# A change to a kernel

A Trainium2 kernel in raw Bass. Each change is traced through the code before it is run; then its result is given, and at the end why.

## The inputs

From the reference program:

~~~python
D_MODEL = 1024
BATCH = 1
SEQ = 1024
DEPTH = 1
DEC_BATCH = 8
DEC_SEQ = 1
PAST_LEN = 8192
PAGE_SIZE = 128
N_MEM = 256
D_MIX = D_MODEL
D_CONV = D_MIX // 2
D_GLA = D_MIX - D_CONV
CONV_W = 31
GLA_HEADS = 4
GLA_DK = D_GLA // 2 // GLA_HEADS
GLA_DV = D_GLA // GLA_HEADS
GLA_RANK = 16
GLA_TAU = 16.0
GLA_CHUNK = 16
XA_HEADS = 4
XA_HD = D_MODEL // XA_HEADS
D_FF = 4 * D_MODEL
EPS = 1e-6
D_IN = 2 * D_CONV + 2 * GLA_HEADS * GLA_DK + GLA_HEADS * GLA_DV + D_GLA + GLA_RANK
kernel_name = 'hybrid_conformer_gla_xattn_decoder_step'
_drawn_inputs = setup_inputs
def setup_inputs(seed: int = 0) -> dict:
    key = jax.random.key(seed)
    ks = jax.random.split(key, 32)
    f32 = jnp.float32
    def nrm(k, shape, scale):
        return scale * jax.random.normal(k, shape, f32)
    return {
        'x_prompt': nrm(ks[0], (BATCH, SEQ, D_MODEL), 1.0),
        'x_sample': nrm(ks[1], (DEC_BATCH, DEC_SEQ, D_MODEL), 1.0),
        'cache_conv': nrm(ks[2], (DEPTH, DEC_BATCH, CONV_W - 1, D_CONV), 0.5),
        'state_gla': nrm(ks[3], (DEPTH, DEC_BATCH, GLA_HEADS, GLA_DK, GLA_DV), 1.0),
        'cache_mem_k': nrm(ks[4], (DEPTH, DEC_BATCH, N_MEM, XA_HEADS, XA_HD), 1.0),
        'cache_mem_v': nrm(ks[5], (DEPTH, DEC_BATCH, N_MEM, XA_HEADS, XA_HD), 1.0),
        'mem_prompt': nrm(ks[6], (BATCH, N_MEM, D_MODEL), 1.0),
        'norm_mix_g': 1.0 + nrm(ks[7], (DEPTH, D_MODEL), 0.02),
        'w_in': nrm(ks[8], (DEPTH, D_MODEL, D_IN), D_MODEL ** -0.5),
        'w_alpha': nrm(ks[9], (DEPTH, GLA_RANK, GLA_HEADS * GLA_DK), GLA_RANK ** -0.5),
        'b_alpha': nrm(ks[10], (DEPTH, GLA_HEADS * GLA_DK), 0.1),
        'w_dw': nrm(ks[11], (DEPTH, CONV_W, D_CONV), CONV_W ** -0.5),
        'b_dw': nrm(ks[12], (DEPTH, D_CONV), 0.02),
        'conv_ln_g': 1.0 + nrm(ks[13], (DEPTH, D_CONV), 0.02),
        'conv_ln_b': nrm(ks[14], (DEPTH, D_CONV), 0.02),
        'gla_norm_g': 1.0 + nrm(ks[15], (DEPTH, GLA_DV), 0.02),
        'w_out': nrm(ks[16], (DEPTH, D_MIX, D_MODEL), D_MIX ** -0.5),
        'norm_xa_g': 1.0 + nrm(ks[17], (DEPTH, D_MODEL), 0.02),
        'mem_norm_g': 1.0 + nrm(ks[18], (DEPTH, D_MODEL), 0.02),
        'w_xq': nrm(ks[19], (DEPTH, D_MODEL, D_MODEL), D_MODEL ** -0.5),
        'w_xk': nrm(ks[20], (DEPTH, D_MODEL, D_MODEL), D_MODEL ** -0.5),
        'w_xv': nrm(ks[21], (DEPTH, D_MODEL, D_MODEL), D_MODEL ** -0.5),
        'w_xo': nrm(ks[22], (DEPTH, D_MODEL, D_MODEL), D_MODEL ** -0.5),
        'norm_ffn_g': 1.0 + nrm(ks[23], (DEPTH, D_MODEL), 0.02),
        'w_up': nrm(ks[24], (DEPTH, D_MODEL, D_FF), D_MODEL ** -0.5),
        'w_down': nrm(ks[25], (DEPTH, D_FF, D_MODEL), D_FF ** -0.5),
        'final_g': 1.0 + nrm(ks[26], (D_MODEL,), 0.02),
    }
def setup_inputs(seed=0):
    import zlib
    import numpy as np
    out = dict(_drawn_inputs(seed))
    spreads = {}
    factors = {'b_dw': 3.599,
     'conv_ln_g': 5.849,
     'conv_ln_b': 7.665,
     'gla_norm_g': 6.857,
     'norm_xa_g': 8.0,
     'mem_norm_g': 2.897,
     'norm_ffn_g': 3.363,
     'final_g': 2.745}
    for name, (base, spread) in spreads.items():
        noise = np.random.default_rng([zlib.crc32(name.encode()), seed]).standard_normal(out[name].shape)
        drawn = base * np.exp(spread * noise) if base else spread * noise
        out[name] = __import__('jax').numpy.asarray(drawn.astype(out[name].dtype))
    for name, factor in factors.items():
        out[name] = (out[name] * factor).astype(out[name].dtype)
    return out
~~~

## The kernel

This version passes the check below. Parts that the changes do not touch are left out, as marked.

~~~python
from contextlib import ExitStack
import concourse.bass as bass
from concourse import mybir
F32 = mybir.dt.float32
F32R = mybir.dt.float32r
I8 = mybir.dt.int8
ALU = mybir.AluOpType
ACT = mybir.ActivationFunctionType
AX = mybir.AxisListType.X
P = 128
D = 1024
KT = D // P
SEQ = 1024
NS = 8
T = NS + SEQ
NB = 3
CB = T // NB
MEM = 256
EPS = 1e-6
DC = 512
CT = DC // P
CW = 31
H = 4
DK = 64
DV = 128
RANK = 16
TAU = 16.0
C = 128
NC_ = SEQ // C
# ... lines 30 to 61 left out
MISC = {name: n for n, name in enumerate(
    [name for p in range(T_OUT) for b in range(NB) for name in SLOTS.get((p, b), ()) if name[0] != "v"]
    + [("kt", g) for g in range(4)] + [("sum", r, pair) for r in range(2) for pair in range(2)] + [("smp", 0)]
    + [("sum", 2, pair) for pair in range(2)] + [("smp_turn", 0)] + [("sum", 3, pair) for pair in range(2)] + [("smp_sum", 0)])}
# ... lines 66 to 68 left out
for _h in range(H):
# ... lines 70 to 81 left out
NPAR = P_WDW + CT * CW
def build(nc, a, o):
    names = ExitStack()
    with names:
        base = (nc.sbuf_base + 31) // 32 * 32
        def at(name, offset, shape, dt=F32):
            return nc.alloc_sbuf_tensor_at(name, shape, dt, offset=base + offset)
        def sem(name):
            return names.enter_context(nc.semaphore(name))
        SPLIT = KT * 2 * T * 4
        a_op = at("a_op", 0, [P, KT, 2, T], F32R)
# ... lines 93 to 101 left out
        k_raw = at("k_raw", o1, [P, 2, MEM])
        v_raw = at("v_raw", o1 + 2 * MEM * 4, [P, 2, MEM])
# ... lines 104 to 109 left out
        ones = at("ones", o1 + 512, [P, P])
        par = at("par", o1 + 1024, [P, NPAR])
        o2 = o1 + 1024 + (NPAR * 4 + 31) // 32 * 32
        mask = at("mask", o2, [P, len(LEVELS) + 1, P], I8)
        o2 += 1024
        walpha = at("walpha", o2, [P, 2 * P])
        walpha_mask = at("o_strip", o2 - 1024, [P, P])
        o2 += 1024
        small = at("small", o2, [P, 192])
        o2 += 768
        m_rstd = at("m_rstd", o2, [P, MEM])
        o2 += MEM * 4
        o1 = (o2 + 31) // 32 * 32
# ... lines 123 to 130 left out
        o_r = o_v + NC_ * DC * 4
        o_sm = o_r + H * T * 4
# ... lines 133 to 138 left out
        v_tok = at("v_tok", o_v, [P, NC_, DC])
        r_t = at("r_t", o_u, [P, H, CW - 1 + SEQ])
# ... lines 141 to 147 left out
        m_op = at("m_op", o_v, [P, KT, 2, MEM], F32R)
        m_raw = at("m_raw", o_r, [P, KT, MEM])
        mvt = at("mvt", o_r + 2 * T * 4, [P, 2, 2, MEM])
        m_out = at("m_out", o_r + 3 * T * 4, [P, 2, 2, MEM])
        msq = at("msq", o_z, [P, KT, MEM])
        smp_prod = rstd[:, 0:NS * CW]
        v_feat = [conv_in[:, 0, 0:T], conv_in[:, 1, 0:T]]
        ln_sum = rstd[:, :]
        ln_sq = [tmp[:, 0, :], conv_in[:, 3, 0:T], tmp[:, 0, :]]
        sc_t = at("sc_t", o_r, [P, 2, NC_, 2, C])
# ... lines 158 to 164 stand in the diff
        o_strip = walpha_mask
        o_sample = small[:, 160:192]
        sample_norm = small[:, 80:112]
        vb = [acc[:, 0:NS * DV], at("vb1", o_cs, [P, NS * DV])]
        ox = o1 + SPLIT
        k_op = at("k_op", ox, [P, 2, 2, 2, MEM], F32R)
        v_op = at("v_op", ox + 8192, [P, 2, 2, 2, MEM], F32R)
        ex = at("ex", ox + 16384, [P, NC_, MEM])
        ex_smp = at("ex_smp", ox + 24576, [P, H, MEM])
        qzs = at("qzs", ox + 28672, [P, 2, 2, NS, 33])
        assert 28672 + 2 * 2 * NS * 33 * 4 <= KT * T * 4
        cache_a = [at(f"cache_a{i}", (4 + 2 * i) * 2 * T * 4, [P, NS, 2 * MEM]) for i in range(2)]
        cache_b = [at(f"cache_b{i}", o1 + 16384 * i, [P, NS, 2 * MEM]) for i in range(4)]
# ... lines 178 to 181 left out
        PS = [names.enter_context(nc.psum_tensor(f"ps{i}", [P, NB, 512], F32)) for i in range(2)]
# ... lines 183 to 247 left out
        state_ready = sem("state_ready")
        gla_out = sem("gla_out")
# ... lines 250 to 252 left out
        v_spilled = sem("v_spilled")
        v_broadcast = sem("v_broadcast")
        sample_kv = sem("sample_kv")
        sample_state = sem("sample_state")
        sample_out_read = sem("sample_out_read")
        sample_squared = sem("sample_squared")
# ... lines 259 to 264 stand in the diff
        x_reloaded = [sem("x_reloaded0"), sem("x_reloaded1"), sem("x_reloaded2")]
        x_spilled = sem("x_spilled")
        q_block_done = sem("q_block_done")
        q_evicted = sem("q_evicted")
        q_high = sem("q_high")
        q_low = sem("q_low")
# ... lines 271 to 308 left out
        def pcols(i):
            return PS[i][:, :, 0:CB]
        def prompt(t2):
            return t2[:, :, NS:T]
        NR = NC_ // 2
        def round_cols(t3, r, par_):
            return t3[:, :, NS + 2 * C * r:NS + 2 * C * (r + 1)].rearrange("p (a b) n -> p a b n", b=2)[:, :, par_, :]
        def by_head(v):
            return v.rearrange("p (h s) -> p h s", h=H)
        def bank_of(t):
            return t % 2 if t <= T_XQ else 0 if t < T_XO else (t + 1) % 2
        def pt_cols(h, part):
            return a_op[:, 2 * h:2 * h + 2, part, NS + 512:NS + 1024]
# ... lines 322 to 345 left out
        def kv_pair(g):
            return PS[0][:, g % NB, :].rearrange("p (a n) -> p a n", a=2)
# ... lines 348 to 357 left out
        END_BANK = PS[bank_of(N_T - 1)]
        END_RSTD = PS[1 - (bank_of(N_T - 1))]
        root = small[:, 0:6]
        go_bank = [[PS[1][:, 0, :], PS[1][:, 1, :]], [PS[1][:, 2, :], PS[0][:, 2, :]]]
# ... lines 362 to 366 left out
        def _(sp):
# ... lines 368 to 381 left out
            def key_cache(h):
                return a["cache_k"][:, :, 2 * h * MEM:2 * (h + 1) * MEM].rearrange("s p n -> p s n")
# ... lines 384 to 393 left out
            for t in range(4, T_XO + 3):
# ... lines 395 to 416 left out
                if t == T_OUT + 2:
                    sp.wait_ge(v_spilled, 16)
                    wait_full(sp, ("unit", N_UNITS - 1, 1))
                    for pair in range(2):
                        for par_ in range(2):
                            h = 2 * pair + par_
                            sp.dma_start(vb[pair][DK * par_:DK * (par_ + 1), :].rearrange("p (s v) -> p s v", s=NS),
                                         v_spill[:, h * DV:(h + 1) * DV].unsqueeze(0).broadcast_to([DK, NS, DV])
# ... lines 425 to 431 stand in the diff
                    sp.wait_ge(sample_state, 2)
                    sp.dma_start(o["gla_s"], st_smp.rearrange("p a (s v) -> p a s v", s=NS)).then_inc(gla_states_stored, 16)
                    sp.wait_ge(gla_gated, H)
                    sp.dma_start(x_res[:, 2:KT, :], a["x"][:, 2:KT, :]).then_inc(x_res_loaded[1], 16)
                if T_OUT + 3 <= t < T_XQ + 3:
# ... lines 437 to 449 left out
                for h in range(1, H):
# ... lines 451 to 487 left out
        def _(gp):
# ... lines 489 to 495 left out
            link(gp.memset(ones[:, :], 1.0))
            link(gp.affine_select(out=ident[:, :], in_=ident[:, :], compare_op=ALU.not_equal, fill=1.0,
# ... lines 498 to 500 left out
            def masks():
# ... lines 502 to 504 left out
                link(gp.affine_select(out=even, in_=even, compare_op=ALU.is_equal, fill=0.0,
                                      base=0, pattern=[[-2, C // 2], [0, 1]], channel_multiplier=1))
                for l, s in enumerate(LEVELS):
                    even, odd = even_odd(mask[:, l + 1, :], s)
                    link(gp.memset(even, 0))
                    nb = C // (2 * s)
                    link(gp.affine_select(out=odd, in_=odd, compare_op=ALU.is_ge, fill=0.0,
                                          base=0, pattern=[[-2 * s, nb], [0, s]], channel_multiplier=1))
                    link(gp.affine_select(out=odd, in_=odd, compare_op=ALU.is_ge, fill=0.0,
# ... lines 514 to 522 left out
            def decay_tree():
                gp.wait_ge(a_ready, 1)
                for s in LEVELS:
# ... lines 526 to 530 left out
                    if s < C // 2:
                        o_ = 2 * SEQ - 2 * SEQ // s
                        dst = a_products[:, o_:o_ + SEQ // s].rearrange("p (a n) -> p a n", a=2)
                    else:
                        dst = small[:, 0:16].rearrange("p (a c) -> p a c", a=2)
                    link(gp.tensor_tensor(dst, v[:, :, :, 0], v[:, :, :, 1], ALU.mult))
                gp.engine_nop().then_inc(tree_ready, 1)
            def lo(t, slot):
# ... lines 539 to 543 left out
                for k in (0, KT // 2):
                    part = slice(k, k + KT // 2)
                    src = raw(t)[:, part, :] if isinstance(t, int) else w_raw[:, slot, part, :]
                    gp.tensor_tensor(split(t, slot)[:, 1, part, :], src,
                                     split(t, slot)[:, 0, part, :].bitcast(F32), ALU.subtract).then_inc(w_low_done, 1)
# ... lines 549 to 576 left out
            for par_ in range(2):
                rows = slice(DK * par_, DK * (par_ + 1))
# ... lines 579 to 587 left out
            for m in range(CT):
                gp.wait_ge(operand_high, 16 + m + 1)
                gp.tensor_tensor(a_op[:, m, 1, :], conv_y[:, m, :], a_op[:, m, 0, :].bitcast(F32), ALU.subtract).then_inc(conv_low, 1)
# ... lines 591 to 605 left out
        def _(act):
# ... lines 607 to 612 left out
            def w_high(t, slot, count=None):
# ... lines 614 to 625 left out
                act.activation(split(t, slot)[:, 0, :, :], src, ACT.Copy).then_inc(w_high_done, 1)
# ... lines 627 to 648 left out
            def mem_root():
                act.wait_ge(sums_ready, 1)
                act.activation(m_rstd[:, :], M[0][:, 0:MEM], ACT.Sqrt, bias=small[:, 128:129], scale=1.0 / D).then_inc(sums_read, 1)
# ... lines 652 to 666 left out
            def norm_x():
                act.wait_ge(sums_ready, 1 + NB)
                act.activation(cols(rstd[:, :]), pcols(1), ACT.Ln, bias=small[:, 128:129], scale=1.0 / D).then_inc(sums_read, NB)
                act.wait_ge(sums_read, 1 + NB)
                act.activation(pcols(1), cols(rstd[:, :]), ACT.Exp, scale=-0.5).then_inc(rstd_ready, 1)
            def x_high(k):
# ... lines 673 to 675 left out
                act.activation(a_op[:, k, 0, :], x_in[:, k, :], ACT.Copy).then_inc(operand_high, 1)
            def read(name, src, dst, **kw):
                bank, b, _ = misc(name)
                wait_full(act, name)
                act.activation(dst, src(bank), ACT.Copy, **kw).then_inc(misc_free[b], 1)
# ... lines 681 to 717 left out
            def evict(i, b):
# ... lines 719 to 723 left out
                if 0 <= ic < 8 and ic % 2 == 0:
                    m = ic // 2
                    if b == 0:
# ... lines 727 to 729 left out
                        act.activation(conv_smp[:, m, :, CW - 1], bank[:, 0:NS], ACT.Copy).then_inc(sample_value_read, 1)
                        act.activation(conv_in[:, m, CW - 1:CW - 1 + CB - NS], bank[:, NS:CB], ACT.Copy).then_inc(signal, 1)
                    else:
                        c0 = CW - 1 - NS + b * CB
                        act.activation(conv_in[:, m, c0:c0 + CB], bank, ACT.Copy).then_inc(signal, 1)
# ... lines 735 to 739 left out
                elif i == I_A:
                    act.activation(a_lr[:, cols_], bank, ACT.Copy).then_inc(signal, 1)
                elif i < I_Q:
                    if i == I_K and b == 0:
                        act.wait_ge(operand_low, 16)
                    act.activation(k_t[:, i - I_K, cols_], bank, ACT.Copy).then_inc(signal, 1)
                elif i < I_V:
                    act.activation(q_t[:, i - I_Q, cols_], bank, ACT.Copy, scale=DK ** -0.5).then_inc(signal, 1)
                elif i < I_R:
# ... lines 749 to 754 left out
                    act.activation(v_feat[m % 2][:, cols_], bank, ACT.Copy).then_inc(signal, 1)
# ... lines 756 to 771 left out
            def v_read(m, g):
# ... lines 773 to 775 left out
                if g < 2:
                    src = PS[1][:, 2, :].rearrange("p (c n) -> p c n", c=4)
                    dst = v_tok[:, 4 * g:4 * g + 4, m * P:(m + 1) * P]
                else:
                    src = PS[1][0:NS, 2, 0:P]
                    dst = v_smp[:, m * P:(m + 1) * P]
                act.activation(dst, src, ACT.Copy).then_inc(v_read_done, 1)
            def q_copy(u):
# ... lines 784 to 792 left out
                for par_ in range(2):
                    rows = slice(DK * par_, DK * (par_ + 1))
                    dst = qz[pair][rows, :].rearrange("p (c a n s) -> p c a n s", c=NC_, a=2, s=s_)[:, :, par_, :, :]
                    src = even_odd(q_t[rows, pair, NS:T], s_)[0 if l == 0 else 1].rearrange("p (c n) s -> p c n s", c=NC_)
                    act.activation(dst, src, ACT.Copy).then_inc(q_copied, 1)
            def block_select(u):
                l, pair, s = unit(u)
                for g in range(2):
# ... lines 801 to 804 left out
                    for n_ in range(C // (2 * s)):
                        rows = slice(2 * s * n_, 2 * s * n_ + s)
                        ins = act.activation(dst[rows, :, n_, 1, :], src[rows, :, n_, :], ACT.Copy)
                        if n_ == C // (2 * s) - 1:
# ... lines 809 to 815 left out
            def key_read(g):
                read(("kt", g), lambda b: b[:, :].rearrange("p (c a n) -> p c a n", c=2, a=2), k_in[:, 2 * g:2 * g + 2, :, :])
            for i in range(N_IN):
                for b in range(NB):
# ... lines 820 to 837 left out
                    if (i, b) == (I_C + 1, 0):
# ... lines 839 to 841 left out
                        act.activation(small[:, 16:32].rearrange("p (a s) -> p a s", a=2), la[:, :, 0:NS],
                                       ACT.Copy).then_inc(decays_ready, 1)
# ... lines 844 to 858 left out
                    if (i, b) == (I_R + 3, 1):
                        act.activation(small[:, 130:131], small[:, 128:129], ACT.Ln)
                        act.wait_ge(var_ready, 1)
                        link(act.activation(cols(ln_sum), pcols(1), ACT.Ln, bias=small[:, 128:129], scale=1.0 / DC))
# ... lines 863 to 865 left out
                act.activation(conv_y[:, m, :], conv_y[:, m, :], ACT.Silu, bias=par[:, P_LNB + m:P_LNB + m + 1],
                               scale=par[:, P_LNG + m:P_LNG + m + 1]).then_inc(conv_silu, 1)
            def conv_high(m):
                act.wait_ge(conv_silu, m + 1)
                act.activation(a_op[:, m, 0, :], conv_y[:, m, :], ACT.Copy).then_inc(operand_high, 1)
# ... lines 871 to 884 stand in the diff
            key_read(3)
            silu(2)
            silu(3)
            act.wait_ge(tile_done, T_OUT)
            square_round(0)
# ... lines 890 to 902 left out
            link(act.activation(sample_norm, bank[:, 0:H * NS], ACT.Ln, bias=small[:, 128:129], scale=1.0 / DV))
            act.activation(sample_norm, sample_norm, ACT.Exp, scale=-0.5).then_inc(sample_rstd, 1)
            for pair in range(2):
                wait_read(act, ("sum", 3, pair))
            for h in range(H):
                rows = sc_t[:, h // 2, :, h % 2, :]
                act.activation(rows, rows, ACT.Exp, scale=-0.5).then_inc(gla_rstd, 1)
            act.wait_ge(sample_gated, 2)
            for h in range(H):
                act.wait_ge(gla_gated, h + 1)
                act.activation(a_op[:, CT + h, 0, :], r_t[:, h, 0:T], ACT.Copy).then_inc(operand_high, 1)
            act.wait_ge(gla_states_stored, 32)
            def residual_tile(t, m, gain, n_op, n_sq):
                act.wait_ge(ps_free, t + 1)
                if gain is not None:
                    act.activation(b_op[:, m, 0, :], x_res[:, m, :], ACT.Copy,
# ... lines 919 to 926 left out
            def key_high(h):
# ... lines 928 to 932 left out
                act.activation(k_op[:, h % 2, 0, :, :], k_raw[:, :, :], ACT.Copy).then_inc(k_high_done, 1)
            def value_high(h):
# ... lines 935 to 937 left out
                act.activation(v_op[:, h % 2, 0, :, :], v_raw[:, :, :], ACT.Copy).then_inc(v_high_done, 1)
            def q_top(n, b):
# ... lines 940 to 942 left out
                c_ = slice(b * CB, (b + 1) * CB)
                act.activation(a_op[:, n, 0, c_], tmp[:, n % 2, c_], ACT.Copy).then_inc(q_high, 1)
            def exps(n):
# ... lines 946 to 950 left out
                for i in range(2 if kind == "s" else 1):
                    dst = ex[:, 2 * p + i, :] if kind == "s" else ex_smp[:, h, :]
                    act.activation(dst, M[n % 2][:, i * MEM:(i + 1) * MEM], ACT.Exp, bias=small[:, 32 + col + i:33 + col + i],
                                   scale=HD ** -0.5, accum_out=small[:, 40 + col + i:41 + col + i]).then_inc(exp_ready, 1)
# ... lines 955 to 957 left out
            def pt_round(h, u):
# ... lines 959 to 962 left out
                act.activation(pt_cols(h, 0), PS[1][:, 0:2, :], ACT.Copy).then_inc(pt_high, 1)
            def attn_round(h, u):
                for d in range(2):
                    act.wait_ge(attn_out, 4 * h + (d + 1 if u == 0 else 4))
                    act.activation(a_op[:, 2 * h + d, 0, NS + 512 * u:NS + 512 * (u + 1)], PS[1][:, d, :],
                                   ACT.Copy).then_inc(attn_high, 1)
# ... lines 969 to 1010 left out
            act.wait_ge(sample_attn_turned, H)
            act.activation(a_op[:, :, 0, 0:NS], M[1][:, 64:128].rearrange("p (k s) -> p k s", s=NS),
                           ACT.Copy).then_inc(sample_attn_high, 1)
# ... lines 1014 to 1017 left out
            def up(t, j, m, count):
# ... lines 1019 to 1022 left out
                act.activation(dst, tmp[:, j, :], ACT.Copy).then_inc(hidden_high, 1)
# ... lines 1024 to 1053 left out
            for b, (c0, w) in enumerate(END_BLOCKS):
# ... lines 1055 to 1062 left out
                if b > 0:
                    r0, n_ = END_ROOT[b], len(END_GROUPS[b])
                    act.activation(root[:, r0:r0 + n_], M[b % 2][:, 0:n_], ACT.Sqrt, bias=small[:, 128:129], scale=1.0 / D).then_inc(root_ready, 1)
                    continue
                act.activation(rstd[:, c0:c0 + w], M[0][:, 0:w], ACT.Ln, bias=small[:, 128:129], scale=1.0 / D).then_inc(sums_read, 1)
# ... lines 1068 to 1071 left out
        def _(pe):
            def tile_product(t, slot, src, blocks, k_wait, ks=range(KT), bank=None):
                ps = PS[slot if bank is None else bank]
                for k in ks:
                    if k == 0 and (not isinstance(t, int) or t >= 2):
                        pe.wait_ge(ps_free, t - 1)
                    if k % (KT // 2) == 0:
                        pe.wait_ge(w_low_done, t * 2 + (1 + k // (KT // 2)))
                    k_wait(k)
                    for j, (wp, xp) in enumerate(((0, 0), (0, 1), (1, 0))):
                        for c0, w in blocks:
                            last = pe.matmul(ps[:, c0 // CB, 0:w], w_split[:, slot, wp, k, :], src[:, k, xp, c0:c0 + w],
                                             start=(k == 0 and j == 0), stop=(k == KT - 1 and j == 2))
                if ks[-1] == KT - 1:
                    last.then_inc(tile_done, 1)
            ALL = [(b * CB, CB) for b in range(NB)]
            def wait_lo(n0):
                return lambda k: pe.wait_ge(operand_low, n0 + k + 1)
            def no_wait(k):
                return None
            def sums(need, n_sums, width=None):
                pe.wait_ge(squares_summed, need)
                for j, (c0, w) in enumerate(ALL if width is None else [(0, width)]):
                    if j >= 2:
                        pe.wait_ge(sums_read, n_sums + j - 1)
                    pe.matmul(M[j % 2][:, 0:w], ones[:, :], acc[:, c0:c0 + w], start=True, stop=True).then_inc(sums_ready, 1)
            def fill(name, ops):
                bank, b, n = misc(name)
                if n >= 1:
                    pe.wait_ge(misc_free[b], n)
                ops(bank).then_inc(misc_full[b], 1)
            def mv_turn(g):
                def ops(bank):
                    for j in range(2):
                        for mt in range(2):
                            last = pe.transpose(bank[:, (2 * mt + j) * P:(2 * mt + j + 1) * P],
                                                mvt[:, g % 2, j, mt * P:(mt + 1) * P], ident[:, :])
                    return last
# ... lines 1110 to 1126 left out
            def channel_sum(signal):
                for b in range(NB):
                    last = pe.matmul(PS[1][:, b, 0:CB], ones[:, :], ln_sum[:, b * CB:(b + 1) * CB], start=True, stop=True)
                last.then_inc(signal, 1)
            def unit_scores(u, g):
                l, pair, s = unit(u)
                def ops(bank):
                    for j in range(4):
                        c = 4 * g + j
                        last = pe.matmul(bank[:, j * C:(j + 1) * C], k_t[:, pair, NS + C * c:NS + C * (c + 1)],
                                         qz[pair][:, C * c:C * (c + 1)], start=True, stop=True)
                    return last
# ... lines 1139 to 1144 left out
                fill(("unit", u, g), ops)
            def key_turn(g):
                def ops(bank):
                    for j in range(4):
                        c, pair = 2 * g + j // 2, j % 2
                        last = pe.transpose(bank[:, j * P:(j + 1) * P], k_t[:, pair, NS + C * c:NS + C * (c + 1)], ident[:, :])
                    return last
                fill(("kt", g), ops)
            def in_block(i, b, ks=range(KT)):
# ... lines 1154 to 1156 left out
                for k in ks:
# ... lines 1158 to 1161 left out
                    for j, (wp, xp) in enumerate(((0, 0), (0, 1), (1, 0))):
                        last = pe.matmul(PS[0][:, b, 0:CB], w_split[:, p % 2, wp, k, :], a_op[:, k, xp, b * CB:(b + 1) * CB],
# ... lines 1164 to 1180 left out
            def x_sums():
                pe.wait_ge(squares_summed, 1 + KT)
                for b in range(NB):
                    pe.matmul(PS[1][:, b, 0:CB], ones[:, :], acc[:, b * CB:(b + 1) * CB], start=True, stop=True).then_inc(sums_ready, 1)
            def first_in_tile():
                pe.wait_ge(ps_free, T_IN)
                pe.wait_ge(w_loaded[0], 16 * (T_IN // 4 + 1))
                for k0 in (0, 4):
                    pe.wait_ge(x_normed, k0 + 4)
                    for b in range(NB):
                        for g in range(4):
                            last = pe.matmul(PS[0][32 * g:32 * g + 32, b, 0:CB], raw(T_IN)[:, k0 + g, 0:32],
# ... lines 1193 to 1219 left out
            for n_kv in range(T_IN):
                kv_product(n_kv)
                if n_kv == 2:
                    sums(1, 0, MEM)
# ... lines 1224 to 1235 left out
                        in_block(i, b, range(4, KT))
                    elif i >= 1:
                        in_block(i, b)
                    between(T_IN + i, b)
            def chunk_sum(c):
# ... lines 1241 to 1250 stand in the diff
                    pe.wait_ge(ps_free, T_OUT)
                if r >= 2:
                    pe.wait_ge(gla_square, 2 * (r - 1))
                parts = [(j, 2 * r + j % 2, j // 2, par_) for j in range(4) for par_ in range(2)]
                for j, c, pair, par_ in parts:
# ... lines 1256 to 1262 stand in the diff
                        last = pe.matmul(go_bank[r % 2][par_][:, j * C:(j + 1) * C], state[p0:p0 + DK, c - 1, pair, :],
                                         q_t[p0:p0 + DK, pair, NS + C * c:NS + C * (c + 1)], start=False, stop=(j == 3))
# ... lines 1265 to 1274 stand in the diff
                    for pair in range(2):
                        for g in range(2):
                            for j in range(4):
                                s, w0 = 4 * g + j, 6 - 2 * (2 * pair + g)
                                last = pe.matmul(bank[32 * j:32 * j + 32, 0:DV], strip[:, pair, s, w0:w0 + 32],
                                                 values(pair)[:, s * DV:(s + 1) * DV], start=(first and pair == 0 and g == 0),
# ... lines 1281 to 1286 left out
            key_turn(3)
            for g in range(2):
                wait_read(pe, ("unit", N_UNITS - 1, g))
            pe.wait_ge(q_updated, 16)
            pe.wait_ge(conv_normed, CT)
            outputs(0)
# ... lines 1293 to 1305 stand in the diff
            fill(("smp", 0), sample_out)
            sums_of(2)
            outputs(3)
            wait_read(pe, ("smp", 0))
            fill(("smp_turn", 0), lambda bank: pe.transpose(bank[:, 0:P], o_strip[:, :], ident[:, :]))
            def wait_conv(k):
                pe.wait_ge(conv_low, k + 1)
            def wait_gla(k):
# ... lines 1314 to 1321 stand in the diff
            tile_product(t + 1, (t + 1) % 2, a_op, ALL, wait_conv, range(0, CT))
            for t, ks in ((T_OUT, range(CT, CT + 1)), (T_OUT + 1, range(CT, CT + 1)),
                          (T_OUT, range(CT + 1, KT)), (T_OUT + 1, range(CT + 1, KT))):
                tile_product(t, t % 2, a_op, ALL, wait_gla, ks)
            for m in range(2, KT):
                t = T_OUT + m
                tile_product(t, t % 2, a_op, ALL, no_wait)
            sel = ident[:, :].rearrange("p (j r) -> p r j", r=32)[:, 0:2, :]
            def scores(n):
# ... lines 1331 to 1336 left out
                if kind == "s":
# ... lines 1338 to 1340 left out
                    for i in range(2):
                        c0 = NS + C * (2 * p + i)
                        for k in range(2):
                            for j, (qp, kp) in enumerate(((0, 0), (0, 1), (1, 0))):
                                last = pe.matmul(bank[:, i * MEM:(i + 1) * MEM], a_op[:, 2 * h + k, qp, c0:c0 + C],
                                                 k_op[:, h % 2, kp, k, :], start=(k == 0 and j == 0), stop=(k == 1 and j == 2))
                else:
# ... lines 1348 to 1353 left out
                    for g in range(2):
                        for k in range(2):
                            for j in range(4):
                                s = 4 * g + j
                                last = pe.matmul(bank[32 * j:32 * j + 32, 0:MEM], qzs[:, h % 2, k, s, 1 - g:33 - g],
                                                 keys[:, s, k * MEM:(k + 1) * MEM], start=(g == 0 and k == 0), stop=(g == 1 and k == 1))
# ... lines 1360 to 1363 left out
            def turn(h, u):
                pe.wait_ge(probs_ready, NC_ * h + 4 * (u + 1))
# ... lines 1366 to 1371 left out
                for mt in range(2):
                    for j in range(4):
                        last = pe.transpose(PS[1][:, mt, j * C:(j + 1) * C], ex[:, 4 * u + j, mt * P:(mt + 1) * P], ident[:, :])
                last.then_inc(probs_turned, 1)
            def values(h, u):
                pe.wait_ge(pt_low, 2 * h + u + 1)
                pe.wait_ge(v_low_done, h + 1)
                for d in range(2):
                    for mt in range(2):
                        for j, (vp, pp) in enumerate(((0, 0), (0, 1), (1, 0))):
                            last = pe.matmul(PS[1][:, d, :], v_op[:, h % 2, vp, mt, d * P:(d + 1) * P], pt_cols(h, pp)[:, mt, :],
# ... lines 1383 to 1406 left out
            def sample_back(h):
                pe.wait_ge(sample_attn_read, h + 1)
                pe.wait_ge(sample_probs_placed, H)
# ... lines 1410 to 1413 left out
            def q_block(n, b):
# ... lines 1415 to 1419 left out
                for k in range(KT):
                    if b == 0 and k % (KT // 2) == 0:
                        pe.wait_ge(w_low_done, t * 2 + 1 + k // (KT // 2))
                    for j, (wp, xp) in enumerate(((0, 0), (0, 1), (1, 0))):
                        last = pe.matmul(PS[0][:, b, 0:CB], w_split[:, t % 2, wp, k, :], b_op[:, k, xp, b * CB:(b + 1) * CB],
# ... lines 1425 to 1509 left out
            for m in range(2, KT):
                t = T_XO + m
                tile_product(t, t % 2, a_op, ALL, no_wait, bank=bank_of(t))
# ... lines 1513 to 1519 left out
            def ffn_group(g, first=False, rest=0):
                with pe.Fori(1 if first else 0, KT // 2) as i:
                    for j in range(2):
                        tile_product(g * 16 + i * 2 + (T_FF + j), (T_FF + j) % 2, b_op, ALL, no_wait, bank=bank_of(T_FF + j))
# ... lines 1524 to 1527 left out
            tile_product(T_FF, T_FF % 2, b_op, ALL, wait_lo(24), bank=bank_of(T_FF))
            sums(25, 7)
            tile_product(T_FF + 1, (T_FF + 1) % 2, b_op, ALL, no_wait, bank=bank_of(T_FF + 1))
# ... lines 1531 to 1547 left out
            def end_sum_wide():
                c0, w = END_BLOCKS[0]
                pe.wait_ge(squares_summed, 25 + KT - 2 + 2)
                pe.matmul(M[0][:, 0:w], ones[:, :], acc[:, c0:c0 + w], start=True, stop=True).then_inc(sums_ready, 1)
# ... lines 1552 to 1566 left out
            for j, c0 in enumerate(END_GROUPS[1]):
                last = pe.matmul(M[1][:, j:j + 1], acc[:, c0:c0 + P], ones[:, 0:1], start=(j == 0), stop=(j == 2))
# ... lines 1569 to 1575 left out
            for j, c0 in enumerate(END_GROUPS[2]):
                pe.matmul(M[0][:, j:j + 1], acc[:, c0:c0 + P], ones[:, 0:1], start=(j == 0), stop=False)
            pe.wait_ge(end_square, 6)
            for j, c0 in enumerate(END_GROUPS[2]):
                last = pe.matmul(M[0][:, j:j + 1], tmp[:, 1, c0:c0 + P], ones[:, 0:1], start=False, stop=(j == 1))
# ... lines 1581 to 1583 left out
        def _(dve):
# ... lines 1585 to 1590 left out
            dve.memset(small[:, 128:129], EPS).then_inc(eps_ready, 1)
            def low(dst, src, gain, hi, sem_, need):
                dve.wait_ge(sem_, need)
                if gain is None:
                    return dve.tensor_tensor(dst, src, hi.bitcast(F32), ALU.subtract)
                return dve.scalar_tensor_tensor(out=dst, in0=src, scalar=gain, in1=hi.bitcast(F32),
                                                op0=ALU.mult, op1=ALU.subtract)
            def first_low(k0):
                part = slice(k0, k0 + KT // 2)
                dve.tensor_tensor(w_split[:, 0, 1, part, :], w_raw[:, 0, part, :], w_split[:, 0, 0, part, :].bitcast(F32),
                                  ALU.subtract).then_inc(w_low_done, 1)
# ... lines 1602 to 1609 left out
            dve.tensor_reduce(acc[:, 0:MEM], msq[:, :, :].rearrange("p k n -> p n k"), AX, ALU.add).then_inc(squares_summed, 1)
            def kv_evac(g):
# ... lines 1612 to 1622 left out
                dve.tensor_tensor(dst, kv_pair(g), m_rstd[:, :].unsqueeze(1).broadcast_to([P, 2, MEM]), ALU.mult).then_inc(ps_free, 2)
# ... lines 1624 to 1636 left out
            def x_low(k):
                low(a_op[:, k, 1, :], x_in[:, k, :], None, a_op[:, k, 0, :], operand_high, 8 + k + 1).then_inc(operand_low, 1)
# ... lines 1639 to 1660 left out
            x_low(1)
            kv_evac(6)
            x_low(2)
            kv_evac(7)
            for k in range(3, KT):
# ... lines 1666 to 1672 stand in the diff
            def taps(count):
                nonlocal n_taps
                for m, w in TAPS[n_taps:n_taps + count]:
                    src = halves(conv_in[:, m, w:w + SEQ])
                    t_ = par[:, P_WDW + m * CW + w:P_WDW + m * CW + w + 1]
                    if w == 0:
                        link(dve.tensor_scalar(conv_acc, src, t_, par[:, P_BDW + m:P_BDW + m + 1], ALU.mult, ALU.add))
                    elif w < CW - 1:
                        link(dve.scalar_tensor_tensor(out=conv_acc, in0=src, scalar=t_, in1=conv_acc, op0=ALU.mult, op1=ALU.add))
                    else:
                        link(dve.scalar_tensor_tensor(out=halves(conv_y[:, m, NS:T]), in0=src, scalar=t_, in1=conv_acc,
                                                      op0=ALU.mult, op1=ALU.add))
                        dve.engine_nop().then_inc(taps_done, 1)
                n_taps += count
# ... lines 1687 to 1715 left out
            def level_select(u, g):
# ... lines 1717 to 1729 left out
                mk = even_odd(mask[:, l, :], s_)[e].unsqueeze(1).broadcast_to([P, 8, C // (2 * s_), s_])
# ... lines 1731 to 1739 left out
            dve.scalar_tensor_tensor(out=la[:, :, :], in0=la[:, :, :], scalar=0.0, in1=lnz[:, :, :],
                                     op0=ALU.min, op1=ALU.subtract).then_inc(log_a_ready, 1)
# ... lines 1742 to 1746 left out
            link(dve.tensor_copy(small[:, 64:80].rearrange("p (a s) -> p a s", a=2), k_t[:, :, 0:NS]))
# ... lines 1748 to 1750 left out
            for u in range(N_UNITS):
                unit_step(u)
                taps((1, 5, 1, 5, 1, 5, 1, 6, 1, 7, 3)[u] if u <= 10 else 0)
                if u == 10:
                    assert n_taps == len(TAPS)
# ... lines 1756 to 1767 left out
                    else:
                        dve.wait_ge(centered_summed, m)
                        dve.tensor_tensor(ln_sum, ln_sum, ln_sq[m - 1], ALU.add).then_inc(centered_summed, 1)
            dve.wait_ge(ln_scale_ready, 1)
            for m in range(CT):
# ... lines 1773 to 1791 stand in the diff
                    for h in range(H):
                        wait_in_tile(dve, I_R + h)
                dve.wait_ge(gla_out, r + 1)
                for par_ in range(2):
# ... lines 1796 to 1801 stand in the diff
            state_after(2)
# ... lines 1803 to 1815 stand in the diff
            for pair in range(2):
                src = bank[:, 0:P].rearrange("p (j x a g b) -> p a g j x b", j=4, a=2, g=2, b=2, x=4)[:, pair, :, :, 0, :]
# ... lines 1818 to 1823 stand in the diff
                                     op0=ALU.mult, op1=ALU.mult).then_inc(sample_gated, 1)
            dve.wait_ge(sample_gated, 1)
            dve.wait_ge(sample_rstd, 1)
            dve.tensor_tensor(r4, r4, by_head(sample_norm), ALU.mult).then_inc(sample_gated, 1)
            def gate(h):
                dve.wait_ge(gla_rstd, h + 1)
                dve.wait_ge(gla_products, 2 * NR)
                r3 = r_t[:, h, NS:T].rearrange("p (c n) -> p c n", n=C)
                dve.tensor_tensor(r3, r3, sc_t[:, h // 2, :, h % 2, :], ALU.mult).then_inc(gla_gated, 1)
            def gla_rest(h):
                low(a_op[:, CT + h, 1, :], r_t[:, h, 0:T], None, a_op[:, CT + h, 0, :], operand_high, 21 + h).then_inc(gla_low, 1)
# ... lines 1835 to 1842 left out
            def residual_tile(t, m, gain, n_op, n_sq):
                dve.wait_ge(tile_done, t + 1)
                dve.tensor_tensor(cols(x_res[:, m, :]), cols(x_res[:, m, :]), pcols(bank_of(t)), ALU.add).then_inc(ps_free, 1)
                if gain is not None:
# ... lines 1847 to 1858 left out
            def key_low(h):
                dve.wait_ge(k_high_done, h + 1)
                dve.tensor_tensor(k_op[:, h % 2, 1, :, :], k_raw[:, :, :], k_op[:, h % 2, 0, :, :].bitcast(F32),
                                  ALU.subtract).then_inc(k_low_done, 1)
            def value_low(h):
                dve.wait_ge(v_high_done, h + 1)
                dve.tensor_tensor(v_op[:, h % 2, 1, :, :], v_raw[:, :, :], v_op[:, h % 2, 0, :, :].bitcast(F32),
                                  ALU.subtract).then_inc(v_low_done, 1)
            def row_max(n):
# ... lines 1868 to 1870 left out
                link(dve.tensor_reduce(small[:, 32 + col:32 + col + w], M[n % 2][:, 0:w * MEM].rearrange("p (a n) -> p a n", a=w),
                                       AX, ALU.max))
                dve.tensor_scalar(small[:, 32 + col:32 + col + w], small[:, 32 + col:32 + col + w], -(HD ** -0.5), None,
                                  ALU.mult).then_inc(max_ready, 1)
            def row_scale(n):
# ... lines 1876 to 1878 left out
                link(dve.reciprocal(small[:, 40 + col:40 + col + w], small[:, 40 + col:40 + col + w]))
                for i in range(w):
                    part = ex[:, 2 * p + i, :] if kind == "s" else ex_smp[:, h, :]
                    dve.tensor_scalar(part, part, small[:, 40 + col + i:41 + col + i], None,
# ... lines 1883 to 1889 left out
            def pt_rest(h, u):
                dve.wait_ge(pt_high, 2 * h + u + 1)
                dve.tensor_tensor(pt_cols(h, 1), PS[1][:, 0:2, :], pt_cols(h, 0).bitcast(F32), ALU.subtract).then_inc(pt_low, 1)
            def attn_rest(h, u):
                for d in range(2):
                    dve.wait_ge(attn_high, 4 * h + 2 * u + d + 1)
                    c0 = NS + 512 * u
                    dve.tensor_tensor(a_op[:, 2 * h + d, 1, c0:c0 + 512], PS[1][:, d, :],
                                      a_op[:, 2 * h + d, 0, c0:c0 + 512].bitcast(F32), ALU.subtract).then_inc(attn_low, 1)
# ... lines 1899 to 1907 left out
            def q_evict(n, b):
# ... lines 1909 to 1914 left out
                c_ = slice(b * CB, (b + 1) * CB)
                signal = ps_free if b == LAST_BLOCK else q_evicted
                dve.tensor_tensor(tmp[:, j, c_], PS[bank_of(t)][:, b, 0:CB], rstd[:, c_], ALU.mult).then_inc(signal, 1)
            def q_rest(n, b):
                h, j = n // 2, n % 2
                c_ = slice(b * CB, (b + 1) * CB)
                low(a_op[:, n, 1, c_], tmp[:, j, c_], None, a_op[:, n, 0, c_], q_high, NB * n + b + 1).then_inc(q_low, 1)
# ... lines 1922 to 1992 left out
            dve.tensor_tensor(a_op[:, :, 1, 0:NS], M[1][:, 64:128].rearrange("p (k s) -> p k s", s=NS),
                              a_op[:, :, 0, 0:NS].bitcast(F32), ALU.subtract).then_inc(sample_attn_low, 1)
# ... lines 1995 to 1998 left out
            def up(t, j, m, count):
# ... lines 2000 to 2005 left out
                dve.tensor_tensor(dst, tmp[:, j, :], hi, ALU.subtract).then_inc(hidden_low, 1)
# ... lines 2007 to 2131 left out
~~~

## The check

Each version is built for the chip and then run in the instruction-level simulator with its race detector on. The run must end, and the outputs must be finite and agree with the reference within bounds. A version can fail by a data race, a semaphore race, a deadlock, NaN or inf, wrong values, a read of memory that it has not written, or a refusal by the build. The simulator fills memory that was never written with NaN and refuses most reads of bytes that still belong to an earlier tile. The race detector takes semaphore waits and drains, with what follows from them, as order. Queue order serves between TensorE's matmuls and transposes, except in the row-tile case below; on another engine it does not order a compute instruction's write after an earlier compute instruction's read, whatever the distance. It also counts as data races, when nothing orders them, two engines on one PSUM bank and 32-partition quadrant, reads included; two matmuls from different row tiles of one tiling mode into one bank and quadrant; and two Pool instructions in which different Q7 cores both read or both write the same 16 partitions, the cores being counted from each operand's start partition. A wait on an engine's compute instruction covers its earlier compute instructions. Most reads of SBUF or PSUM bytes last written under another tensor's name are refused, padding included.

## Change 1, to the kernel above

~~~diff
--- before.py
+++ after.py
@@ -158,7 +158,10 @@
         qz = [acc[:, 0:SEQ], at("qz1", o_cs, [P, SEQ])]
         k_in = at("k_in", o_tmp, [P, NC_, 2, P])
         state = at("state", o_z, [P, NC_, 2, DV])
-        sq_t = at("sq_t", (KT - 2) * 2 * T * 4, [P, H, T])
+        sq_low = at("sq_low", (KT - 2) * 2 * T * 4, [P, 2, H, 2 * C], F32R)
+        sq_high = at("sq_high", (KT - 2) * 2 * T * 4 + 2 * H * 2 * C * 4, [P, 2, H, 2 * C], F32R)
+        sq_raw = at("sq_raw", (KT - 2) * 2 * T * 4, [P, 2, H, 2 * C])
+        ones_high = at("ones_high", o2 - MEM * 4, [P, P], F32R)
         st_smp = at("st_smp", o_k, [P, 2, SEQ])
         q_strip = rstd[:, 0:2 * NS * 38].rearrange("p (a s w) -> p a s w", a=2, s=NS)
         qd_strip = at("qd_strip", CT * 2 * T * 4, [P, 2, NS, 38])
@@ -259,6 +262,9 @@
         sample_rstd = sem("sample_rstd")
         sample_gated = sem("sample_gated")
         gla_square = sem("gla_square")
+        square_high = sem("square_high")
+        square_split = sem("square_split")
+        ones_ready = sem("ones_ready")
         gla_rstd = sem("gla_rstd")
         gla_products = sem("gla_products")
         gla_gated = sem("gla_gated")
@@ -425,7 +431,7 @@
                                          ).then_inc(v_broadcast, 16)
                     wait_full(sp, ("kt", 3))
                     sp.dma_start(st_smp.rearrange("p a (s v) -> p a s v", s=NS), a["state"]).then_inc(gla_state_loaded, 16)
-                    sp.wait_ge(state_ready, H * NC_)
+                    sp.wait_ge(state_ready, 2 * NC_)
                     sp.dma_start(o["gla_p"], state[:, NC_ - 1, :, :]).then_inc(gla_states_stored, 16)
                     sp.wait_ge(gla_square, 2 * NR)
                     sp.dma_start(x_res[:, 0:2, :], a["x"][:, 0:2, :]).then_inc(x_res_loaded[0], 16)
@@ -871,14 +877,19 @@
             def square_round(r):
                 for par_ in range(2):
                     act.wait_ge(gla_products, 2 * r + par_ + 1)
-                    act.activation(round_cols(sq_t, r, par_), go_bank[r % 2][par_].rearrange("p (a n) -> p a n", a=2),
+                    act.activation(sq_raw[:, r % 2, par_:H:2, :], go_bank[r % 2][par_].rearrange("p (a n) -> p a n", a=2),
                                    ACT.Square).then_inc(gla_square, 1)
+                for par_ in range(2):
+                    act.wait_ge(gla_square, 2 * r + par_ + 1)
+                    act.activation(sq_high[:, r % 2, par_:H:2, :], sq_raw[:, r % 2, par_:H:2, :],
+                                   ACT.Copy).then_inc(square_high, 1)
             def log_round(r):
                 for pair in range(2):
                     bank, b, _ = misc(("sum", r, pair))
                     wait_full(act, ("sum", r, pair))
                     act.activation(sc_t[:, pair, 2 * r:2 * r + 2, :, :], bank[:, :].rearrange("p (b c n) -> p c b n", b=2, n=C),
                                    ACT.Ln, bias=small[:, 128:129], scale=1.0 / DV).then_inc(misc_free[b], 1)
+            act.activation(ones_high[:, :], ones[:, :], ACT.Copy).then_inc(ones_ready, 1)
             silu(0)
             silu(1)
             key_read(2)
@@ -1241,10 +1252,11 @@
                 if c % 2 == 0:
                     wait_read(pe, ("kt", c // 2))
                 if c >= 2:
-                    pe.wait_ge(state_ready, 4 * (c - 1))
-                for pair in range(2):
-                    last = pe.matmul(PS[0][:, c % 2, pair * 256:(pair + 1) * 256], k_in[:, c, pair, :],
-                                     v_tok[:, c, pair * 256:(pair + 1) * 256], start=True, stop=True)
+                    pe.wait_ge(state_ready, 2 * (c - 1))
+                for h in range(H):
+                    rows, pair = slice(DK * (h % 2), DK * (h % 2 + 1)), h // 2
+                    last = pe.matmul(PS[0][rows, c % 2, pair * DV:(pair + 1) * DV], k_in[:, c, pair, rows],
+                                     v_tok[:, c, h * DV:(h + 1) * DV], start=True, stop=True)
                 last.then_inc(chunk_kv, 1)
             def outputs(r):
                 if r == 1:
@@ -1256,7 +1268,7 @@
                     h = 2 * pair + par_
                     last = pe.matmul(go_bank[r % 2][par_][:, j * C:(j + 1) * C], v_tok[:, c, h * DV:(h + 1) * DV],
                                      sc_t[:, pair, c, par_, :], start=(j == 0), stop=False)
-                pe.wait_ge(state_ready, 4 * (2 * r + 1))
+                pe.wait_ge(state_ready, 2 * (2 * r + 1))
                 for j, c, pair, par_ in parts:
                     if c >= 1:
                         p0 = DK * par_
@@ -1265,10 +1277,14 @@
                 last.then_inc(gla_out, 1)
             def sums_of(r):
                 for pair in range(2):
-                    pe.wait_ge(gla_square, 2 * (r + 1))
-                    fill(("sum", r, pair), lambda bank: pe.matmul(bank[:, :].rearrange("p (b n) -> p b n", b=2), ones[:, :],
-                                                                  sq_t[:, 2 * pair:2 * pair + 2, NS + 2 * C * r:NS + 2 * C * (r + 1)],
-                                                                  start=True, stop=True))
+                    def ops(bank):
+                        for part in (sq_high, sq_low):
+                            last = pe.matmul(bank[:, :].rearrange("p (b n) -> p b n", b=2), ones_high[:, :],
+                                             part[:, r % 2, 2 * pair:2 * pair + 2, :], start=part is sq_high, stop=part is sq_low)
+                        return last
+                    pe.wait_ge(ones_ready, 1)
+                    pe.wait_ge(square_split, r + 1)
+                    fill(("sum", r, pair), ops)
             def sample_out(bank):
                 for strip, values in ((qd_strip, lambda pair: st_smp[:, pair, :]), (q_strip, lambda pair: vb[pair])):
                     first = strip is qd_strip
@@ -1293,13 +1309,13 @@
             chunk_sum(2)
             chunk_sum(3)
             outputs(1)
-            sums_of(0)
             chunk_sum(4)
             chunk_sum(5)
+            sums_of(0)
             outputs(2)
-            sums_of(1)
             chunk_sum(6)
             chunk_sum(7)
+            sums_of(1)
             pe.wait_ge(gla_state_loaded, 16)
             pe.wait_ge(sample_kv, 2)
             pe.wait_ge(q_strip_ready, 1)
@@ -1314,8 +1330,8 @@
                 pe.wait_ge(gla_low, k - CT + 1)
             t = T_OUT
             tile_product(t, t % 2, a_op, ALL[:2], wait_conv, range(0, 2))
+            tile_product(t, t % 2, a_op, ALL[2:], no_wait, range(0, 2))
             sums_of(3)
-            tile_product(t, t % 2, a_op, ALL[2:], no_wait, range(0, 2))
             pe.wait_ge(sample_squared, 1)
             fill(("smp_sum", 0), lambda bank: pe.matmul(bank[:, 0:H * NS], ones[:, :], sample_norm, start=True, stop=True))
             tile_product(t, t % 2, a_op, ALL, wait_conv, range(2, CT))
@@ -1666,7 +1682,6 @@
                 x_low(k)
             dve.wait_ge(x_normed, KT)
             n_taps = 0
-            conv_acc =            n_taps = 0
             conv_acc = PS[1][:, 0:2, :]
             def halves(ap):
                 return ap.rearrange("p (a n) -> p a n", a=2)
@@ -1773,19 +1788,18 @@
                 dve.tensor_tensor(cols(conv_y[:, m, :]), cols(conv_y[:, m, :]), pcols(1), ALU.mult).then_inc(conv_normed, 1)
             def state_after(c):
                 dve.wait_ge(chunk_kv, c + 1)
-                for h in range(H):
-                    p0, pair = DK * (h % 2), h // 2
-                    kvp = PS[0][p0:p0 + DK, c % 2, h * DV:(h + 1) * DV]
+                for pair in range(2):
+                    kvp = PS[0][:, c % 2, pair * DV:(pair + 1) * DV]
                     if c == 0:
-                        if h == 0:
+                        if pair == 0:
                             dve.wait_ge(decays_ready, 1)
                             dve.wait_ge(q_updated, 16)
-                        dve.tensor_copy(state[p0:p0 + DK, 0, pair, :], kvp).then_inc(state_ready, 1)
+                        dve.tensor_copy(state[:, 0, pair, :], kvp).then_inc(state_ready, 1)
                     else:
-                        if h == 0:
-                            dve.wait_ge(state_ready, H * c)
-                        dve.scalar_tensor_tensor(out=state[p0:p0 + DK, c, pair, :], in0=state[p0:p0 + DK, c - 1, pair, :],
-                                                 scalar=small[p0:p0 + DK, pair * NC_ + c:pair * NC_ + c + 1], in1=kvp,
+                        if pair == 0:
+                            dve.wait_ge(state_ready, 2 * c)
+                        dve.scalar_tensor_tensor(out=state[:, c, pair, :], in0=state[:, c - 1, pair, :],
+                                                 scalar=small[:, pair * NC_ + c:pair * NC_ + c + 1], in1=kvp,
                                                  op0=ALU.mult, op1=ALU.add).then_inc(state_ready, 1)
             def gate_round(r):
                 if r == 0:
@@ -1796,6 +1810,10 @@
                     r4 = round_cols(r_t[:, :, 0:T], r, par_)
                     dve.scalar_tensor_tensor(out=r4, in0=go_bank[r % 2][par_].rearrange("p (a n) -> p a n", a=2),
                                              scalar=par[:, P_GLAG:P_GLAG + 1], in1=r4, op0=ALU.mult, op1=ALU.mult).then_inc(gla_products, 1)
+            def square_low(r):
+                dve.wait_ge(square_high, 2 * (r + 1))
+                dve.tensor_tensor(sq_low[:, r % 2, :, :], sq_raw[:, r % 2, :, :],
+                                  sq_high[:, r % 2, :, :].bitcast(F32), ALU.subtract).then_inc(square_split, 1)
             state_after(0)
             state_after(1)
             gate_round(0)
@@ -1803,13 +1821,16 @@
             state_after(3)
             gate_round(1)
             state_after(4)
+            square_low(0)
             state_after(5)
             gate_round(2)
             state_after(6)
+            square_low(1)
             state_after(7)
             bank, b, _ = misc(("smp", 0))
             wait_full(dve, ("smp", 0))
             dve.tensor_copy(o_strip[:, :], bank[:, 0:DV]).then_inc(misc_free[b], 1)
+            square_low(2)
             gate_round(3)
             bank, b, _ = misc(("smp_turn", 0))
             wait_full(dve, ("smp_turn", 0))
@@ -1818,6 +1839,7 @@
                 dst = o_sample[:, 16 * pair:16 * pair + 16].rearrange("p (b g j) -> p g j b", b=2, g=2)
                 link(dve.tensor_copy(dst, src))
             dve.engine_nop().then_inc(misc_free[b], 1)
+            square_low(3)
             dve.engine_nop().then_inc(sample_out_read, 1)
             r4 = r_t[:, :, 0:NS]
             dve.scalar_tensor_tensor(out=r4, in0=by_head(o_sample), scalar=par[:, P_GLAG:P_GLAG + 1], in1=r4,
~~~

### Trace

1. The diff, in order.
 - `sq_t` becomes `sq_low`, `sq_high` and `sq_raw`, each [P,2,H,2C], and `ones_high` is new.
 - Three semaphores are new: `square_high`, `square_split`, `ones_ready`.
 - The SP wait on `state_ready` goes from H*NC_ to 2*NC_.
 - ACT `square_round` squares into `sq_raw`, then copies to `sq_high`. ACT also writes `ones_high`.
 - `chunk_sum` makes four 64-row products in bank c%2 of PS[0]. `outputs` waits 2*(2r+1).
 - `sums_of` makes two F32R products per pair. `sums_of(0)` and `sums_of(1)` move later.
 - The T_OUT product over `ALL[2:]` moves ahead of `sums_of(3)`.
 - An assignment to `conv_acc` is dropped.
 - `state_after` works per pair on 128 partitions. `square_low(0..3)` is added on DVE.

2. Space and names. `sq_low` takes 2*4*256*4 = 8192 bytes and `sq_high` another 8192. Together they use 16384 of the 16512 bytes of `a_op` slices 6 and 7. `sq_raw` shares bytes with `sq_low`. ACT writes `sq_raw`, and ACT and DVE read it under that name. DVE then writes `sq_low`, and PE reads it as `sq_low`. In every slot the last writer's name matches the next reader's. `ones_high` starts at `o2 - MEM*4`, which is `m_rstd`'s start as printed, and fits in its 1024 bytes. Lines 123 to 130 are left out. `m_rstd`'s printed reads are the early `kv_evac` calls.

3. Shapes. `par_:H:2` takes heads par_ and par_+2. In `go_bank`, j//2 is the pair and j%2 the chunk, so `a` is the pair and n = 256. These agree. The sum matmul has F32R on both operands, 2 x 256 = 512 output columns and one bank. Start is on `sq_high` and stop on `sq_low`, so the accumulation is well formed. `Copy` on ACT and subtract on DVE into F32R have the form of the existing splits.

4. Does `chunk_sum` still give the same values? For h=3, rows are 64:128, pair is 1 and columns are 128:256, with `k_in[:, c, 1, 64:128]` against head 3 of `v_tok`. `state_after` reads `PS[0][:, c%2, 128:256]` for pair 1, whose lower half is head 2 and upper half head 3. The matmul for h=2 starts in quadrants where h=0 has already written. The Trainium skill's PSUM page says `first_mm` clears bits and leaves data, so head 0's finished sum stays. All four matmuls use K=128, so no two row tiles meet.

5. `state_ready` arithmetic. There are two increments per chunk. `chunk_sum(2)` waits 2, meaning `state_after(0)` has freed bank 0. `chunk_sum(5)` waits 8, meaning chunk 3. `chunk_sum(7)` waits 12, meaning chunk 5. `outputs(0)` waits 2, `outputs(2)` waits 10 and reads states through 4, and `outputs(3)` waits 14 and reads through 6. SP waits 16, the total. These close.

6. Slot reuse in `sq_*`. Round 2 overwrites slot 0. ACT first waits `gla_products` 5, from `gate_round(2)`, which waits `gla_out` 3. `outputs(2)` follows `sums_of(0)` on PE, so PE has finished reading slot 0. DVE's `square_low(0)` comes before `gate_round(2)` and its completion was awaited by PE through `square_split`. For round 3, `outputs(3)` follows `sums_of(1)`. For the in-place subtract, DVE waits `square_high` 2(r+1), which is after both ACT copies. No race appears.

7. Could the queues lock?
 - `square_low(0)` follows `state_after(4)`, whose `chunk_sum(4)` precedes `sums_of(0)` on PE.
 - `square_low(1)` follows `state_after(6)`, and `chunk_sum(6)` and `chunk_sum(7)` precede `sums_of(1)`.
 - `square_low(2)` follows the `smp` copy, and PE fills `smp` before `sums_of(2)`.
 - `square_low(3)` follows the `smp_turn` copies, and PE issues that transpose before `sums_of(3)`.
 - `sample_out_read` now comes after `square_low(3)`, which needs `square_high` 8. If ACT waited on `sample_out_read` ahead of `square_round(3)`, a cycle would form. Lines 890 to 902 hold that order and are left out, and nothing printed shows such a placement.

8. What does the moved T_OUT product touch? `tile_product(t, t % 2, a_op, ALL[2:], ...)` writes `PS[t % 2][:, 2, 0:344]`. `go_bank[1]` is `[PS[1][:, 2, :], PS[0][:, 2, :]]`. So for either parity that bank holds one half of round 3's outputs. Its readers are DVE `gate_round(3)` and ACT `square_round(3)`, the last of which raises `gla_square` to 8.

9. What kept PE behind those reads before? The old `sums_of(3)` stood between `ALL[:2]` and `ALL[2:]` and began with `pe.wait_ge(gla_square, 8)`. That wait covered the ACT read and, through `gla_products`, the DVE read. The new order issues the `ALL[2:]` matmuls first, with `no_wait`, and only then reaches `square_split` 4.

10. Does another wait replace it? `ps_free, t - 1` is an older count. `w_low_done` concerns weights. `wait_conv(0)` and `wait_conv(1)` ask for `conv_low` 2, which comes from `conv_high`, whose source is the conv path. `outputs(3)` waits `gla_square` 4, covering rounds 0 and 1. `wait_read(pe, ("smp", 0))` covers a DVE copy that stands before `gate_round(3)`. The `smp_turn` fill waits for the bank last used by `("sum", 2, 0)`, freed by `log_round(2)` on ACT. That would cover `square_round(3)` only if ACT issued it before `log_round(2)`. The order of those two, and the place of the `conv_high` calls, lie in left-out lines 890 to 902. PE makes `sums_of(2)` ready before `outputs(3)`, so `log_round(2)` can run first. No printed wait closes the access.

11. Same question for `ALL[:2]`. In PS[0] the last reader of bank 1 is `state_after(7)`, which precedes the `smp` copy on DVE that PE waits for. In PS[1], banks 0 and 1 are round 2's, squared before `sums_of(2)`. This part closes. The T_OUT+1 product comes after `sums_of(3)` and also closes.

12. Weighing. The numerics, counts, names and slot reuse hold. The exposed access is PE's write to bank 2 against round 3's DVE and ACT reads, whose old guard was `gla_square` 8. The remaining cover would be an ACT order outside the printed lines. The forecast is a PSUM data race, with moderate confidence because of that gap. The hang of step 7 ranks below it.

Verdict before the run: it fails with a data race (chance of passing: 39 in 100).

### Result

The version failed with a data race.

~~~text
PsumBankConflict: PSUM bank conflict (core 0): DVE READ(ps1) and the earlier PE WRITE(ps1) both use PSUM bank 5, partitions 0-31, and nothing orders them: the earlier instruction is PE instruction #2214 and engine DVE is only synchronized with PE instructions through #2196.
Prior Instruction I-4377 :  PE Matmult out=[dt.float32@ps1_set+1024:[[1536, 128], [1, 344]]] in=[dt.float32r@a_op_49_set+3784:[[16512, 128], [1, 344]], dt.float32r@w_split_50_set+2176:[[4096, 128], [1, 128]]] start_tensor_calc=False stop_tensor_calc=False tile_size=(128, 128) tile_position=(0, 0) 
Current Instruction I-8867 : DVE TensorScalarPtr wait:S[gla_out]>=4 out=[dt.float32@r_t_75_set+776:[[4216, 128], [2108, 2], [1, 256]]] in=[dt.float32@ps1_set+1024:[[1536, 128], [1, 512]], dt.float32@par_60_set+52:[[179, 128], [1, 1]], dt.float32@r_t_75_set+776:[[4216, 128], [2108, 2], [1, 256]]] op0=AluOpType.mult reverse0=False op1=AluOpType.mult reverse1=False apply_transpose=False is_tensor_scalar_addr=False is_scalar_tensor_tensor=True is_tensor_tensor_scan=False negate_second_output=False  update:S[gla_products]++1
~~~

## Trying a fix

Steps 8 to 10 found this. Bank 5 is `PS[1][:, 2, :]`: PE I-4377 is the moved `ALL[2:]` product (width 344), DVE I-8867 is `gate_round(3)`'s read (`gla_out` >= 4). A wait for `gla_square` 8 before that product keeps the move and covers both readers.

~~~diff
--- before.py
+++ after.py
@@ -1331,4 +1331,5 @@
             t = T_OUT
             tile_product(t, t % 2, a_op, ALL[:2], wait_conv, range(0, 2))
+            pe.wait_ge(gla_square, 2 * NR)
             tile_product(t, t % 2, a_op, ALL[2:], no_wait, range(0, 2))
             sums_of(3)
~~~

`gla_square` 8 follows both ACT squares of round 3, and each waited for its DVE product, so both readers of bank 5 are finished. The old `sums_of(3)` waited for the same count at this place, so the wait itself should add no deadlock. What remains is the left-out ACT order around `sample_out_read`, which could hide a cycle with `square_low(3)`, and any unprinted use of `ones_high`'s bytes. Neither seems likely. Chance of passing: 83 in 100.

The patched version passed the check.

The run confirms that waiting for `gla_square` 8 before the `ALL[2:]` product is enough for the check; the patched version was not run on a chip. The patch cures the fault and keeps the moved product. It gives up the overlap of that product with round 3's reads. The shared bank rules that out only for the reads of `PS[1][:, 2, :]`, which are over at `gla_square` 7. The count of 8 also waits for the square of `PS[0][:, 2, :]`, which this product does not write; the old order waited for it too. The two risks that the forecast named from left-out lines, a cycle at `sample_out_read` and another use of `ones_high`'s bytes, did not show.

## Why change 1 failed

The deciding rule is in the message: one bank and quadrant, two engines, no order. Before the change `sums_of(3)` stood ahead of the `ALL[2:]` product, and its wait for `gla_square` 8 protected these lines. The Trainium skill's PSUM page says that such an overlap raises a hardware error and spoils reads. Even without overlap in time, if the product's first matmul runs before the reads it overwrites unread data, so a chip could be harmed (not run).

The trace in hindsight. The forecast was right, and steps 8 and 9 decided it. The message settles the parity that step 8 left open: `T_OUT` is odd and the bank is in `PS[1]`.

Step 10 rested on left-out lines, both for the bank that `smp_turn` reuses and for ACT's order around `log_round(2)`. The result settles that no hidden wait ordered this write after the DVE read. Step 7's doubt about a hang through `sample_out_read` is settled too: the patched version keeps `square_low(3)` before that increment and passes.

To carry over. When a block that starts with a wait is moved below other work of the same engine, that work loses the wait. Find which memory it touches (for PSUM, which bank and quadrants), which other engines still use that memory, and whether any order that remains covers those accesses.
